# A change to a kernel

A Trainium2 kernel in raw Bass. Each change is traced through the code before it is run; then its result is given, and at the end why.

## The inputs

From the reference program:

~~~python
D_MODEL = 1024
BATCH = 1
SEQ = 512
DEPTH = 1
CHUNK = 64
Q_BLOCK = 128
FOX_HEADS = 8
FOX_HEAD_DIM = 64
FOX_WIDTH = FOX_HEADS * FOX_HEAD_DIM
DIFF_HEADS = 4
DIFF_HEAD_DIM = 64
DIFF_V_DIM = 2 * DIFF_HEAD_DIM
DIFF_WIDTH = DIFF_HEADS * DIFF_V_DIM
N_BRANCH = 2
IN_COLS = 3 * FOX_WIDTH + FOX_HEADS + 3 * DIFF_WIDTH + N_BRANCH * D_MODEL
N_GROUPS = 4
EXPERTS_PER_GROUP = 8
N_EXPERTS = N_GROUPS * EXPERTS_PER_GROUP
TOP_K_EXPERT = 2
D_EXPERT = D_MODEL // 2
MOE_BLOCK = 128
EPS = 1e-6
MIX_WIDTH = D_MODEL
NSA_WIDTH = MIX_WIDTH // 2
NSA_HEAD_DIM = 64
NSA_HEADS = NSA_WIDTH // NSA_HEAD_DIM
NSA_KV_HEADS = 2
NSA_GROUP = NSA_HEADS // NSA_KV_HEADS
NSA_KV_WIDTH = NSA_KV_HEADS * NSA_HEAD_DIM
CMP_STRIDE = 16
CMP_BLOCK = 2 * CMP_STRIDE
CMP_HIDDEN = 4 * NSA_HEAD_DIM
SEL_BLOCK = 64
N_SELECT = 16
WINDOW = 512
FORCED_SCORE = 1.0e4
MLSTM_WIDTH = MIX_WIDTH - NSA_WIDTH
MLSTM_HEADS = 4
MLSTM_V_DIM = MLSTM_WIDTH // MLSTM_HEADS
MLSTM_QK_DIM = MLSTM_V_DIM // 2
def setup_inputs(seed=0):
    out = dict(first_inputs(seed))
    for name, value in second_inputs(seed + 1).items():
        if name != "x":
            out[name + "_2"] = value
    return out
def setup_inputs(seed=0):
    import zlib
    import numpy as np
    out = dict(_drawn_inputs(seed))
    spreads = {}
    factors = {'lam_q1': 8.0,
     'g_subln': 2.99,
     'b_group': 6.534,
     'b_expert': 4.48,
     'g_final': 3.643,
     'cmp_pos_k_2': 64.0,
     'cmp_pos_v_2': 7.589,
     'conv_b_2': 6.98,
     'mlstm_norm_2': 3.799,
     'mix_norm_post_2': 3.595,
     'xattn_norm_pre_2': 4.37,
     'mem_norm_2': 2.757,
     'xattn_norm_post_2': 16.22,
     'ffn_norm_pre_2': 12.398,
     'ffn_norm_post_2': 24.637}
    for name, (base, spread) in spreads.items():
        noise = np.random.default_rng([zlib.crc32(name.encode()), seed]).standard_normal(out[name].shape)
        drawn = base * np.exp(spread * noise) if base else spread * noise
        out[name] = __import__('jax').numpy.asarray(drawn.astype(out[name].dtype))
    for name, factor in factors.items():
        out[name] = (out[name] * factor).astype(out[name].dtype)
    return out
~~~

## The kernel

This version passes the check below. Parts that the changes do not touch are left out, as marked.

~~~python
from contextlib import ExitStack
from itertools import chain
import numpy as np
import concourse.bass as bass
from concourse import mybir
F32 = mybir.dt.float32
FR = mybir.dt.float32r
U32 = mybir.dt.uint32
ALU = mybir.AluOpType
ACT = mybir.ActivationFunctionType
AX = mybir.AxisListType.X
NEG = -1.0e30
EPS = 1e-6
LAM_INIT = 0.8 - 0.6
CAP = 64
# ... lines 16 to 20 left out
PCOL = {}
# ... lines 22 to 46 left out
        self.table, self.live = {}, False
# ... lines 48 to 52 left out
            self.sems[name] = self.ctx.enter_context(self.nc.semaphore(name.replace(" ", "_")))
# ... lines 54 to 81 left out
def build(nc, io):
    with ExitStack() as ctx:
        S = Signals(nc, ctx)
# ... lines 85 to 100 left out
        tq = sb("tq", 1024)
        cells = sb("cells", 64)
# ... lines 103 to 112 left out
        def C(name, parts=128):
            a, b = CCOL[name]
            return con[0:parts, a:b]
        def Pm(name, i=None, parts=128):
            a, b = PCOL[name]
            return par[0:parts, a:b] if i is None else par[0:parts, a + i:a + i + 1]
# ... lines 119 to 124 left out
        def thirds(ap, k):
            return ap.rearrange("p (k n) -> p k n", k=k)
        ident, ones = C("ident"), C("ones")
# ... lines 128 to 135 left out
        CELL = [cells[:, 8 * i:8 * i + 8] for i in range(8)]
# ... lines 137 to 196 left out
        after = {n: moe_end + i for i, n in enumerate(("mk0", "nq", "cs", "mk1", "mqk", "ck", "wn", "mv", "cv"))}
# ... lines 198 to 257 left out
        NB1 = [[(carve(a + 1024 * m, 512), carve(a + 1024 * m + 512, 512)) for m in range(2)]
               for a in (10240, 4096, 6144, 4096)]
        SRF = [[carve((8192, 9216, 11264)[u % 3] + 512 * m if u != 2 else 6144 + 512 * m, 512) for m in range(2)]
# ... lines 261 to 268 left out
        diag = C("causal").rearrange("p (o n) -> p o n", o=1).broadcast_to([128, 4, 128])
# ... lines 270 to 277 left out
        def kchunks(n):
            return [(128 * j, 128) for j in range(n // 128)]
        def steps(n, lag1, lag2, norm_first=False):
            for s in range(n + lag2):
                if s < n:
                    yield "A", s
                if 1 <= s <= n and norm_first:
                    yield "N", s - 1
                if s < n:
                    yield "B", s
                if 1 <= s <= n and not norm_first:
                    yield "N", s - 1
                if lag1 <= s < n + lag1:
                    yield "C", s - lag1
                yield "beat", s
                if s >= lag2:
                    yield "E", s - lag2
        DIFF = [(h, i) for h in range(4) for i in range(4)]
        FOX = [(p, i) for p in range(4) for i in range(4)]
        NSA = [(p, i, br) for p in range(4) for i, br in [(None, 0)] + [(i, br) for i in range(4) for br in (1, 2)]]
        ML = [(h, i) for h in range(4) for i in range(4)]
        XA = [(h, i) for h in range(4) for i in range(4)]
        RING, BESIDE, ATTENTION = tuple(range(8)), (0, 1), tuple(range(2, 8))
        sub_gain, head_rs, heads_rs = small(1), small(4), cells[:, 48:64]
# ... lines 302 to 394 left out
        NSC = [sc_[:, 256 * i:256 * i + 256] for i in range(2)]
        NPT = [lentpart(1024 + 1024 * i, 1024) for i in range(2)]
        NCELL = [cells[:, 8 * i:8 * i + 8] for i in range(5)]
        cmax, cmask, crec = cells[:, 40:48], cells[:, 48:56], cells[:, 56:64]
        SR2 = [lentpart(512 * i, 512) for i in range(5)]
# ... lines 400 to 406 left out
        hc = [thirds(OT[:, 512 + 128 * kv:640 + 128 * kv], 2) for kv in range(2)]
        cw2 = thirds(OT[:, 1024:1280], 4)
        Usrc = [bass.AP(io["vd"].tensor, io["vd"].offset + 127 + 262144 * p, [[1023, 128], [131072, 2], [1, 896]])
# ... lines 410 to 415 stand in the diff
        mcol = sb("mcol", 32).rearrange("p (w t n) -> p w t n", w=2, t=4)
        wif = sb("wif", 64)[:, :]
        NB3 = [(carve(1024 * i, 512), carve(1024 * i + 512, 512)) for i in range(2)]
        ogT, mout = thirds(carve(2048, 2048), 4), thirds(carve(4096, 2048), 4)
        STACK = [(junk_r[:, 1024:1536], junk_r[:, 1536:2048], arena_r[:, 3584:4096]),
# ... lines 421 to 423 left out
        PT3 = [lentpart(2560 + 512 * i, 512) for i in range(3)]
# ... lines 425 to 440 left out
        def program(live):
            te, ve, se, ge, sp = (nc.tensor, nc.vector, nc.scalar, nc.gpsimd, nc.sync) if live else [Blank()] * 5
            pe_done, ve_done, se_done, ge_done, sp_done = (S.of(e) for e in ("pe", "ve", "se", "ge", "sp"))
            pe_at, ve_at, se_at, ge_at, sp_at = (S.sees(e) for e in ("pe", "ve", "se", "ge", "sp"))
            where, holder, held, turn, pool = {}, [None] * 8, set(), {}, [RING]
            def take(*key, hold=False, banks=None):
                banks = banks or pool[0]
                n = turn.get(banks, 0)
                while banks[n % len(banks)] in held:
                    n += 1
                turn[banks] = n + 1
                b = banks[n % len(banks)]
                if holder[b] is not None:
                    for w in pe_at(("free",) + holder[b]):
                        te.wait_ge(*w)
                holder[b], where[key] = key, b
                if hold:
                    held.add(b)
                return PS[b]
            def give(*key):
                held.discard(where[key])
            def bank(*key):
                return PS[where[key]]
            def mm(out, lhsT, rhs, start, stop):
                return te.matmul(out, lhsT, rhs, start=start, stop=stop)
# ... lines 466 to 471 left out
            def vstep(ins, *events):
                own[0] += 1
                ins.then_inc(*ve_done("vector step", ("vstep", own[0]), *events))
                for w in ve_at(("vstep", own[0])):
                    ve.wait_ge(*w)
# ... lines 477 to 514 left out
            def ve_lead_to(p):
                while led[0] <= p:
                    n = led[0]
                    led[0] += 1
                    e, ks, cs, last, _ = pieces[n]
# ... lines 520 to 524 left out
            def se_lead_to(p):
                while led[1] <= p:
                    n = led[1]
                    led[1] += 1
                    e, ks, cs, _, _ = pieces[n]
# ... lines 530 to 699 left out
                    it.then_inc(*pe_done("tiles turned", ("turned", nm, t, half)))
# ... lines 701 to 740 left out
                ve.tensor_tensor(thirds(gained(nm, t, half), 4), thirds(bank("norm", nm, t, half)[:, :], 4), gain,
                                 ALU.mult).then_inc(
                    *ve_done("tiles gained", ("gained", nm, t, half), ("free", "norm", nm, t, half)))
# ... lines 744 to 783 left out
            def pe_entry(nm, job, x, flips=(), tick=no_tick, stage=None):
                for half in range(2):
# ... lines 786 to 788 left out
                    for c in range(len(jobs[job]) * per_piece(job)):
# ... lines 790 to 792 left out
                        ms = slice(128 * m, 128 * m + 128)
# ... lines 794 to 814 left out
            def ve_softmax(key, scores, sc, cell, segs, neg=3):
                last = len(segs) - 1
                for j, (o, w_, tab) in enumerate(segs):
                    at = neg if j == last else neg + 1
                    it = ve.tensor_tensor_reduce(
                        out=sc[:, o:o + w_], in0=scores[:, o:o + w_], in1=tab, scale=-1.0,
                        scalar=-NEG if j == 0 else cell[:, neg + 1:neg + 2], op0=ALU.add, op1=ALU.min,
                        accum_out=cell[:, at:at + 1])
# ... lines 823 to 826 left out
            def se_softmax(key, sc, cell, n, neg=3, total=4):
                for w in se_at(("max",) + key):
                    se.wait_ge(*w)
                se.activation(sc[:, 0:n], sc[:, 0:n], ACT.Exp, bias=cell[:, neg:neg + 1], scale=-1.0,
                              accum_out=cell[:, total:total + 1]).then_inc(
                    *se_done("powers", ("exp",) + key))
            def pe_turn(key, sc, chunks):
                ps = take(*key)
                for w in pe_at(("norm",) + key):
                    te.wait_ge(*w)
                for n, (o, w_) in enumerate(chunks):
                    it = te.transpose(ps[0:w_, 128 * n:128 * n + 128], sc[:, o:o + w_], ident)
                it.then_inc(*pe_done("scores turned", ("turned",) + key))
            def se_turn(key, pt, chunks, freed):
                w_, m = chunks[0][1], 128 * len(chunks)
                for w in se_at(("turned",) + key, *freed):
                    se.wait_ge(*w)
                se.copy(pt[0:w_, 0:m], bank(*key)[0:w_, 0:m]).then_inc(
                    *se_done("turned copies", ("pt",) + key, ("free",) + key))
            def pe_head(h, key, what, hold=False):
                squares, roots = head_scratch[key][:, 0:512], head_scratch[key][:, 512:1024]
                if what == "mean":
# ... lines 849 to 853 left out
                    it.then_inc(*pe_done("means", ("headmean", key, h)))
                elif what == "spread":
# ... lines 856 to 858 left out
                    mm(ps[:, :], ones, roots, True, True).then_inc(*pe_done("means", ("headspread", key, h)))
            def se_head(h, key, what):
                if what == "mean":
                    for w in se_at(("headmean", key, h)):
                        se.wait_ge(*w)
                    se.activation(head_rs, bank("head", key, h)[:, 0:4], ACT.Sqrt, bias=eps_t,
                                  scale=1.0 / 128.0).then_inc(
                        *se_done("roots", ("headroot", key, h), ("free", "head", key, h)))
            def ve_head_table(h, key, roots):
                ve.tensor_tensor(thirds(head_scratch[key][:, 512:1024], 4),
                                 ident.rearrange("p (o n) -> p o n", o=1).broadcast_to([128, 4, 128]),
                                 roots.rearrange("p (k o) -> p k o", o=1).broadcast_to([128, 4, 128]),
                                 ALU.mult).then_inc(*ve_done("head roots", ("headroots", key, h)))
            def ve_head(h, key, what, gain):
                o2, j = (dout if key == "d" else mout)[:, h, :], head_scratch[key]
                if what == "square":
                    ve.tensor_tensor(j[:, 0:512], o2, o2, ALU.mult).then_inc(*ve_done("head squares", ("headsq", key, h)))
                elif what == "table":
                    for w in ve_at(("headroot", key, h)):
                        ve.wait_ge(*w)
                    vstep(ve.reciprocal(head_rs, head_rs))
                    ve_head_table(h, key, head_rs)
                elif what == "times":
                    for w in ve_at(("headspread", key, h)):
                        ve.wait_ge(*w)
                    vstep(ve.scalar_tensor_tensor(o2, bank("head spread", key, h)[:, :], gain, o2, ALU.mult, ALU.mult),
                          ("headed", key, h), ("free", "head spread", key, h))
            def se_logsig(z, tmp, key):
                sstep(se.activation(tmp, z, ACT.Abs))
                sstep(se.activation(tmp, tmp, ACT.Exp, scale=-1.0))
                se.activation(tmp, tmp, ACT.Ln, bias=1.0).then_inc(*se_done("logarithms", ("log", key)))
            def ve_logsig(dst, z, tmp, key):
# ... lines 891 to 893 left out
                vstep(ve.tensor_tensor(dst, dst, tmp, ALU.subtract))
            def sp_rows_out(kept_rows, rows_, event):
                for w in sp_at(event):
                    sp.wait_ge(*w)
                sp.dma_start(kept_rows, rows_).then_inc(*sp_done("rows stored", ("stored",) + event, by=16))
                for w in sp_at(("stored",) + event):
                    sp.wait_ge(*w)
            def sp_rows(key, hs, kept_rows, tabs, freed):
                for w in sp_at(*freed):
                    sp.wait_ge(*w)
                h, n = hs[0], len(hs)
                src = bass.AP(kept_rows.tensor, kept_rows[h:h + 1, :].offset, [[0, 128], [1024, n], [1, 512]])
# ... lines 906 to 915 stand in the diff
            def ve_low(src, hi, lo, key, c):
                for w in ve_at(("hi8", key, c)):
                    ve.wait_ge(*w)
                ve.tensor_tensor(lo, src, hi.bitcast(F32), ALU.subtract).then_inc(
                    *ve_done("tokens low", ("lo8", key, c)))
            def ge_low(src, hi, lo, key, c):
                for w in ge_at(("hi8", key, c)):
                    ge.wait_ge(*w)
                ge.tensor_tensor(lo, src, hi.bitcast(F32), ALU.subtract).then_inc(
                    *ge_done("tokens low by pool", ("lo8", key, c)))
# ... lines 926 to 936 left out
            def sp_start():
# ... lines 938 to 940 left out
                def first_weights(m):
                    view, src = entries[0]
                    ms = slice(256 * m, 256 * m + 256)
                    sp.dma_start(view(SLOT[place[0]])[:, :, ms], src[:, :, ms]).then_inc(
# ... lines 945 to 947 left out
                sp.dma_start(con[:, :], io["con"]).then_inc(*sp_done("constants", ("con",), by=16))
                sp.dma_start(par[:, :], io["par"]).then_inc(*sp_done("parameters", ("par",), by=16))
# ... lines 950 to 953 left out
                sp.dma_start(lamv[0:64, :], io["lam"]).then_inc(*sp_done("lambdas", ("lam",), by=16))
                sp.dma_start(wff, io["w_ff"]).then_inc(*sp_done("forget weights", ("wff",), by=16))
                sp.dma_start(oh, io["bucket"]).then_inc(*sp_done("buckets", ("oh",), by=16))
                sp.dma_start(rl, io["relT"]).then_inc(*sp_done("biases", ("rl",), by=16))
# ... lines 958 to 963 left out
                sp.dma_start(io["vd"].rearrange("h (a e) n -> (h a) e n", e=8),
                             vr.rearrange("p (o n) -> p o n", o=1).broadcast_to([128, 8, 1024])).then_inc(
# ... lines 966 to 973 left out
            def ve_start():
                ve.memset(eps_t, EPS).then_inc(*ve_done("vector step", ("eps",)))
# ... lines 976 to 1238 left out
                        ve.tensor_copy(heads_rs, bank("head", "d")[:, 0:16]).then_inc(
                            *ve_done("head means kept", ("head means", "d"), ("free", "head", "d")))
# ... lines 1241 to 1255 left out
            def se_gate(job, c):
# ... lines 1257 to 1259 left out
                se.activation(gate_place(job, c, c + 1)[:, 0, :], bank(job, c)[:, :], ACT.Sigmoid,
                              bias=Pm("b_gate", base + c)).then_inc(
                    *se_done("gates", ("gate", job, c), ("free", job, c)))
            def se_gate_later(job, c):
# ... lines 1264 to 1266 left out
                se.activation(gate_place(job, c, c + 1)[:, 0, :], bank(job, c)[:, :], ACT.Identity,
                              bias=Pm("b_gate", base + c)).then_inc(
# ... lines 1269 to 1315 left out
            def ve_fox():
# ... lines 1317 to 1320 left out
                for part, u in steps(16, 2, 3, True):
# ... lines 1322 to 1327 left out
                    cell = CELL[u % 6]
                    if part == "B":
                        for m in range(2):
                            tab, sc = NB1[p][m], SRF[u][m]
# ... lines 1332 to 1338 left out
                    elif part == "N":
# ... lines 1340 to 1342 left out
                        for m in range(2):
                            sc = SRF[u][m]
                            ve.tensor_scalar(sc[:, 0:n], sc[:, 0:n], cell[:, 6 + m:7 + m], None, ALU.mult).then_inc(
# ... lines 1346 to 1354 left out
            def se_fox():
# ... lines 1356 to 1359 left out
                for part, u in steps(16, 2, 3, True):
# ... lines 1361 to 1366 left out
                    if part == "B":
                        for m in range(2):
                            se_softmax(("fs", u, m), SRF[u][m], CELL[u % 6][:, m::2], n, 0, 2)
                    elif part == "C":
                        for m in range(2):
                            se_turn(("ft", u, m), PTF[u % 2][m], kchunks(n), [("mixed", "ft", u - 2)] if u > 1 else [])
                    elif part == "E" and i == 3 and p:
                        for w in se_at(("mixed", "ft", u)):
                            se.wait_ge(*w)
                        se.copy(fqT[:, p, :], bank("fo", p)[:, :]).then_inc(
                            *se_done("scalar copies", ("fout", p), ("free", "fo", p)))
                tick(True)
                go_on(beats)
                S.close("se", "fox")
# ... lines 1381 to 1387 stand in the diff
                two, k = (fox2, c) if c < 4 else (diff2, c - 4)
                return (fqT if c < 4 else dout)[:, k, :], two[0][:, k, :], two[1][:, k, :]
            O_ORDER = (4, 5, 6, 7, 0, 1, 2, 3)
# ... lines 1391 to 1396 left out
            def se_gates():
                for w in se_at(*S.ends("fox")):
                    se.wait_ge(*w)
                def high(c):
                    src, hi, _ = o_parts(c)
# ... lines 1402 to 1420 left out
            def ve_gates():
# ... lines 1422 to 1429 left out
                for half, which in BRANCHES:
                    def times(c):
# ... lines 1432 to 1441 left out
            def ge_gates():
                for w in ge_at(*S.ends("fox")):
                    ge.wait_ge(*w)
                for c in O_ORDER[1::2]:
                    ge_low(*o_parts(c), "O", c)
                for half in range(2):
                    for c in range(4 * half, 4 * half + 4):
                        for w in ge_at(("branch", "a", half, c % 4), ("branch", "b", half, c % 4)):
                            ge.wait_ge(*w)
# ... lines 1451 to 1706 left out
                        *([("free", "logit tiles", j)] if m else []))
# ... lines 1708 to 1769 left out
                vstep(ve.tensor_copy(cnt, counts[:, 4, :]), ("free", "ranks"))
# ... lines 1771 to 2086 left out
                        it.then_inc(*pe_done("tiles turned", ("turned", "mem", t, half)))
# ... lines 2088 to 2223 left out
                vstep(ve.tensor_copy(sx[0:CAP, :], bank("extra roots")[0:CAP, 0:2 * NXC]), ("free", "extra roots"))
# ... lines 2225 to 2493 left out
            def sp_project_nsa():
# ... lines 2495 to 2500 left out
                for p in range(2):
                    sp.dma_start(U[p], Usrc[p]).then_inc(*sp_done(f"position biases {p}", ("U", p), by=16))
# ... lines 2503 to 2507 left out
            def pe_project_nsa():
# ... lines 2509 to 2540 left out
                for t in range(4):
                    it = te.transpose(ps[:, 24 * (3 - t):24 * (3 - t) + 24], gsig[:, 128 * t:128 * t + 128], ident[0:24, 0:24])
                it.then_inc(*pe_done("scores turned", ("gat",)))
                ps = take("mcol")
                for w in pe_at(("mrows",)):
                    te.wait_ge(*w)
# ... lines 2547 to 2554 stand in the diff
                    ve.wait_ge(*w)
                ve_wall()
                walk_F(ve_lead, "nq", 512, ve_keep("nq", lambda c: nq[:, c, :], scale=0.125))
                def windows(kv):
                    pa0 = PCOL[("pos_k", "pos_v")[kv]][0]
                    pos = par[:, pa0:pa0 + 16].rearrange("p (j o) -> p j o", o=1).broadcast_to([128, 16, 31])
# ... lines 2561 to 2568 left out
                ve_lead(cs1)
                key_evacs(ve, ve_at, ve_done, 0, 2, kS)
                windows(0)
# ... lines 2572 to 2578 stand in the diff
                for kv in range(2):
                    for w in ve_at(("cmp2", kv)):
                        ve.wait_ge(*w)
                    ps = bank("cmp2", kv)
                    if kv == 0:
                        for g in range(2):
                            for r in range(2):
                                ve.tensor_copy(kCm[64 * r:64 * r + 64, g, 0:31], ps[0:64, 31 * g:31 * g + 31]).then_inc(
                                    *ve_done("vector copies", ("free", "cmp2", 0)))
                        S.close("ve", "nsa in")
                    else:
                        for i in range(4):
                            ve.tensor_copy(vC4[96 - 32 * i:127 - 32 * i, :, i, :], thirds(ps[0:31, 0:128], 2)).then_inc(
                                *ve_done("vector copies", ("compressed values",), ("free", "cmp2", 1)))
                for w in ve_at(("gat",)):
                    ve.wait_ge(*w)
                ve.tensor_copy(gat, thirds(bank("gat")[:, 0:96], 4)).then_inc(
# ... lines 2596 to 2601 stand in the diff
                for w in se_at(*S.ends("combine")):
                    se.wait_ge(*w)
                se_wall()
# ... lines 2605 to 2624 left out
                se.activation(mcol[:, 1, :, :], thirds(bank("mcol")[:, 16:32], 4), ACT.Exp).then_inc(
                    *se_done("powers", ("mcol1",), ("free", "mcol")))
            def se_conv(c):
                for w in se_at(("prod", "mqk", c), *([("conv", c - 1)] if c else [])):
                    se.wait_ge(*w)
                se.copy(cv[:, 3:515], bank("mqk", c)[:, :]).then_inc(
                    *se_done("scalar copies", ("cv", c), ("free", "mqk", c)))
            def se_conv_gate(c):
                for w in se_at(("conv", c)):
                    se.wait_ge(*w)
                se.activation(qk4[:, c, :], qk4[:, c, :], ACT.Silu, bias=Pm("conv_b", c)).then_inc(
# ... lines 2636 to 2641 left out
            def ve_conv(c):
                w0 = [par[:, wc + 4 * k + c:wc + 4 * k + c + 1] for k in range(4)]
                d = qk4[:, c, :]
# ... lines 2645 to 2649 left out
                        vstep(ve.scalar_tensor_tensor(d, cv[:, k:k + 512], w0[k], d, ALU.mult, ALU.add),
                              *([("conv", c)] if k == 3 else []))
                taps(1, 2)
# ... lines 2653 to 2678 stand in the diff
                n = len(NSA)
                for s in range(n + 3):
                    for part in order:
                        u = s - {"A": 0, "B": 0, "N": 1, "C": 2, "E": 3, "beat": 0}[part]
# ... lines 2683 to 2697 left out
            def pe_nsa():
# ... lines 2699 to 2702 left out
                for part, u in nsa_steps(("A", "C", "beat", "E")):
# ... lines 2704 to 2708 left out
                    if part == "A":
# ... lines 2710 to 2719 left out
                        it.then_inc(*pe_done("scores", ("ns", u)))
                    elif part == "C":
                        sc = nsa_scores(u)
                        for n, turns in enumerate(nsa_turns(u)):
# ... lines 2724 to 2728 left out
                            it.then_inc(*pe_done("scores turned", ("turned", "nt", u, n)))
                    elif part == "E":
# ... lines 2731 to 2734 left out
                        pt = NPT[u % 2]
# ... lines 2736 to 2753 left out
            def ve_compressed(u, part):
                p, _, _ = NSA[u]
                heads = nsa_scores(u)
                sc = thirds(NSC[p % 2], 8)[:, :, 0:31]
                def of_groups(a):
                    return a.rearrange("p (k o) -> p k o", o=1).broadcast_to([128, 8, 31])
                if part == "B":
                    for k in range(2):
                        base = U[p % 2][:, k, 31:32]
                        tab = bass.AP(base.tensor, base.offset, [base.ap[0], [128, 4], [16, 31]])
# ... lines 2764 to 2782 left out
            def ve_nsa():
# ... lines 2784 to 2789 left out
                for part, u in nsa_steps(("B", "N", "beat", "E")):
# ... lines 2791 to 2796 left out
                    cell, sc = NCELL[u % 5], nsa_scores(u)
# ... lines 2798 to 2829 left out
            def se_nsa():
# ... lines 2831 to 2833 left out
                for part, u in nsa_steps(("C", "B", "beat", "E")):
# ... lines 2835 to 2840 left out
                    cell, sc = NCELL[u % 5], nsa_scores(u)
                    if part == "B":
                        for w in se_at(("max", "ns", u)):
                            se.wait_ge(*w)
                        if br == 0:
                            rows8 = thirds(NSC[p % 2], 8)[:, :, 0:31]
                            se.activation(rows8, rows8, ACT.Exp).then_inc(*se_done("powers", ("exp", "ns", u)))
                        else:
                            for k in range(2):
                                it = se.activation(sc[k], sc[k], ACT.Exp, bias=cell[:, 2 + k:3 + k], scale=-1.0,
                                                   accum_out=cell[:, 4 + k:5 + k])
                            it.then_inc(*se_done("powers", ("exp", "ns", u)))
                    elif part == "C":
                        at = 0
                        for n, turns in enumerate(nsa_turns(u)):
# ... lines 2856 to 2858 left out
                            se.copy(NPT[u % 2][:, at:at + m], bank("nt", u, n)[:, 0:m]).then_inc(
                                *se_done("turned copies", ("pt", "nt", u, n), ("free", "nt", u, n)))
                            at += m
                    elif part == "E" and i == 3 and p % 2 and br == 2:
                        for w in se_at(("mixed", "nt", u)):
                            se.wait_ge(*w)
                        se.copy(nq[:, p, :], bank("no", p)[:, :]).then_inc(
# ... lines 2866 to 2868 left out
            def sp_nsa():
                sp_used_jobs("mqk")
                for p in (2, 3):
                    for w in sp_at(("max", "ns", 9 * (p - 2) + 8)):
                        sp.wait_ge(*w)
                    sp.dma_start(U[p % 2], Usrc[p]).then_inc(*sp_done(f"position biases {p % 2}", ("U", p), by=16))
                sp_used_jobs("mv")
                for h in range(2):
                    sp_rows("m", (h,), m_kept, NB3[h][0], [("max", "ns", 26)])
                sp_stack(0)
            def sp_ml():
                for w in sp_at(*S.ends("nsa")):
                    sp.wait_ge(*w)
                sp_stack(1)
                for h in (2, 3):
                    sp_rows("m", (h,), m_kept, NB3[h % 2][0], [("mw", 4 * (h - 2) + 3)])
                    sp_stack(h)
                sp_used_jobs("og")
# ... lines 2887 to 2897 stand in the diff
            def mix_part(c):
                return nq[:, c, :] if c < 4 else mout[:, c - 4, :], Hh[:, c, :], Hl[:, c, :]
            def pe_ml():
# ... lines 2901 to 2934 stand in the diff
                if what == "split":
                    for w in se_at(("prod", "og", 3)):
# ... lines 2937 to 2944 stand in the diff
                se.copy(ogT[:, c, :], bank("og", c)[:, :]).then_inc(*se_done("scalar copies", ("free", "og", c)))
            def se_ogates():
                for w in se_at(*[("free", "og", c) for c in range(4)]):
                    se.wait_ge(*w)
                se.activation(ogT, ogT, ACT.Sigmoid).then_inc(
                    *se_done("gates", *[("gate m", n) for n in range(4)]))
            def se_ml():
                beats = beside(se_lead, ("og", se_ogate, 4, 2))
# ... lines 2953 to 2968 stand in the diff
                            powers(15)
                        go(beats, ml_beats(u) + (u == 13))
                        if u in ML_STACKS:
# ... lines 2972 to 2989 stand in the diff
                            *se_done("scalar copies", ("mout", h), ("free", "mo", h)))
            def ge_ml():
                for h in range(4):
# ... lines 2993 to 2999 stand in the diff
            def ve_ml_side(what, k):
                if what == "gate":
                    for w in ve_at(("gate m", k)):
                        ve.wait_ge(*w)
                    ve.tensor_tensor(mout[:, k, :], mout[:, k, :], ogT[:, k, :], ALU.mult).then_inc(
                        *ve_done("gated", ("gated m", k)))
# ... lines 3006 to 3021 stand in the diff
                            ve_stack(ML_STACKS[u])
# ... lines 3023 to 3044 stand in the diff
                            *ve_done("vector copies", ("mout", h), ("free", "mo", h)))
            def sp_gain(nm, after):
                for w in sp_at(*after):
                    sp.wait_ge(*w)
                sp.dma_start(gpost, io[nm].partition_broadcast(128)).then_inc(
                    *sp_done("row gains", ("gain", nm), by=16))
# ... lines 3051 to 3060 left out
            def se_rows_square(job, nm, half, t):
                sq, _, _ = post_small[nm]
# ... lines 3063 to 3065 left out
                se.activation(scr[t % 2], bank(f"{job}{half}", t)[:, :], ACT.Square, accum_out=sq[:, m:m + 1]).then_inc(
# ... lines 3067 to 3072 left out
            def se_post(job, nm, tick):
                for half in range(2):
                    def square(t):
                        se_rows_square(job, nm, half, t)
                    walk_T(se_lead, f"{job}{half}", square, tick=tick)
            def ve_begin(nm):
# ... lines 3079 to 3081 left out
                ve.tensor_tensor(ss, sq[:, 0:4], sq[:, 4:8], ALU.add).then_inc(*ve_done("square sums", ("psum", nm)))
# ... lines 3083 to 3085 left out
            def se_begin(nm):
                _, ss, rs = post_small[nm]
                for w in se_at(("psum", nm)):
                    se.wait_ge(*w)
                se.activation(rs, ss, ACT.Sqrt, bias=eps_t, scale=1.0 / 1024.0).then_inc(
                    *se_done("roots", ("proot", nm)))
            def ve_finish(nm, y, t):
                _, _, rs = post_small[nm]
                ve.scalar_tensor_tensor(X3[:, t, :], y[:, t, :], rs[:, t:t + 1], X3[:, t, :], ALU.mult, ALU.add).then_inc(
                    *ve_done("x added", ("xplus", nm, t)))
            def ve_tile_bias(nm, a, b):
                sq, bias, _ = post_small[nm]
                for w in ve_at(*[("psq", nm, t) for t in range(a, b)]):
                    ve.wait_ge(*w)
                ve.tensor_scalar(bias[:, a:b], sq[:, a:b], 1.0 / 1024.0, EPS, ALU.mult, ALU.add).then_inc(
                    *ve_done("root biases", *[("pbias", nm, t) for t in range(a, b)]))
            def se_post_root(nm, t):
                sq, bias, rs = post_small[nm]
# ... lines 3104 to 3107 left out
            def ve_tile_finish(nm, y, t):
                _, _, rs = post_small[nm]
# ... lines 3110 to 3156 left out
            def se_wout():
                def high(c):
                    for w in se_at(("gated m", c - 4)):
                        se.wait_ge(*w)
                    src, hi, _ = mix_part(c)
# ... lines 3162 to 3685 left out
        S.table, S.live = S.fresh, True
# ... lines 3687 to 3779 left out
~~~

## The check

Each version is built for the chip and then run in the instruction-level simulator with its race detector on. The run must end, and the outputs must be finite and agree with the reference within bounds. A version can fail by a data race, a semaphore race, a deadlock, NaN or inf, wrong values, a read of memory that it has not written, or a refusal by the build. The simulator fills memory that was never written with NaN and refuses most reads of bytes that still belong to an earlier tile.

## Change 1, to the kernel above

~~~diff
--- before.py
+++ after.py
@@ -410,6 +410,10 @@
                 for p in range(4)]
         qk4, mv = thirds(OT[:, 0:2048], 4), thirds(OT[:, 2048:4096], 4)
         cv = tq[:, 0:515]
+        turned_causal = tq[:, 768:896]
+        turned_diag = turned_causal.rearrange("p (o n) -> p o n", o=1).broadcast_to([128, 4, 128])
+        head_floor = [cells[:, 4 * k:4 * k + 4] for k in range(4)]
+        head_var = cells[:, 16:20]
         r_a, r_b, r_c, r_d = (sr_[0:4, 512 * i:512 * i + 512] for i in range(4))
         r_m = junk[0:4, 0:512]
         r_z = zero_t[0:4, :].broadcast_to([4, 512])
@@ -906,10 +910,10 @@
                 dst = bass.AP(tabs.tensor, tabs.offset, [tabs.ap[0], [1024, n], [1, 512]])
                 sp.dma_start(dst, src).then_inc(
                     *sp_done(f"rows spread {h // n % 2}", *[("rowed", key, k) for k in hs], by=16))
-            def ge_row(key, h, tab):
-                for w in ge_at(("rowed", key, h)):
+            def ge_row(key, h, tab, mask, *ready):
+                for w in ge_at(("rowed", key, h), *ready):
                     ge.wait_ge(*w)
-                ge.tensor_tensor(thirds(tab[1], 4), thirds(tab[0], 4), diag, ALU.add).then_inc(
+                ge.tensor_tensor(thirds(tab[1], 4), thirds(tab[0], 4), mask, ALU.add).then_inc(
                     *ge_done("masked rows", ("masked", key, h)))
             def se_high(src, hi, key, c):
                 se.copy(hi, src).then_inc(*se_done("tokens high", ("hi8", key, c)))
@@ -1381,7 +1385,7 @@
             def ge_fox():
                 for p in range(4):
                     for m in range(2):
-                        ge_row("f", 2 * p + m, NB1[p][m])
+                        ge_row("f", 2 * p + m, NB1[p][m], diag)
                 S.close("ge", "fox")
             BRANCHES = [(half, which) for half in range(2) for which in "ba"]
             def o_parts(c):
@@ -2547,8 +2551,8 @@
                 for n in range(2):
                     for t in range(4):
                         it = te.transpose(ps[:, 16 * n + 4 * t:16 * n + 4 * t + 4],
-                                          (r_c, r_d)[n][:, 128 * t:128 * t + 128], ident[0:4, 0:4])
-                it.then_inc(*pe_done("scores turned", ("mcol",)))
+                                          (r_a, r_d)[n][:, 128 * t:128 * t + 128], ident[0:4, 0:4])
+                te.transpose(ps[:, 128:256], C("causal"), ident).then_inc(*pe_done("scores turned", ("mcol",)))
                 S.close("pe", "nsa in")
             def ve_project_nsa():
                 for w in ve_at(*S.ends("combine")):
@@ -2572,7 +2576,7 @@
                 key_evacs(ve, ve_at, ve_done, 0, 4, kW)
                 windows(1)
                 ve_gate_rows()
-                vstep(ve.tensor_copy(r_m, r_a), ("m row",))
+                vstep(ve.tensor_copy(r_m, r_c), ("m row",))
                 vstep(ve.memset(vC4, 0.0))
                 value_evacs(ve, ve_at, ve_done, 0)
                 ve_lead_to(jobs["mqk"][1])
@@ -2596,6 +2600,8 @@
                     *ve_done("vector copies", ("free", "gat")))
                 for w in ve_at(("mcol",)):
                     ve.wait_ge(*w)
+                ve.tensor_copy(turned_causal, bank("mcol")[:, 128:256]).then_inc(
+                    *ve_done("vector copies", ("turned causal",)))
                 ve.tensor_copy(mcol[:, 0, :, :], thirds(bank("mcol")[:, 0:16], 4)).then_inc(
                     *ve_done("vector copies", ("mcol0",), ("free", "mcol")))
             def se_project_nsa():
@@ -2653,26 +2659,26 @@
                 return lambda: taps(2, 4)
             def stack_rows(h):
                 mine, other = slice(64 * (h % 2), 64 * (h % 2) + 64), slice(64 - 64 * (h % 2), 128 - 64 * (h % 2))
-                return mine, other, qk4[mine, h // 2, :], qk4[mine, 2 + h // 2, :]
+                return mine, other, qk4[mine, 2 + h // 2, :], qk4[mine, h // 2, :]
             def se_stack(h):
-                mine, _, q, k = stack_rows(h)
-                se.copy(STACK[h][0][mine, :], q)
-                se.copy(STACK[h][1][mine, :], k).then_inc(*se_done("stacks high", ("stack high", h)))
+                mine, _, k, q = stack_rows(h)
+                se.copy(STACK[h][0][mine, :], k)
+                se.copy(STACK[h][1][mine, :], q).then_inc(*se_done("stacks high", ("stack high", h)))
             def ve_stack(h):
-                mine, other, q, k = stack_rows(h)
+                mine, other, k, q = stack_rows(h)
                 for w in ve_at(("stack high", h), *([("stored", "m row")] if h == 3 else [])):
                     ve.wait_ge(*w)
-                ve.tensor_tensor(STACK[h][2][mine, :], k, STACK[h][1][mine, :].bitcast(F32), ALU.subtract).then_inc(
+                ve.tensor_tensor(STACK[h][2][mine, :], q, STACK[h][1][mine, :].bitcast(F32), ALU.subtract).then_inc(
+                    *ve_done("stacks low", ("queries low", h)))
+                ve.tensor_tensor(STACK[h][0][other, :], k, STACK[h][0][mine, :].bitcast(F32), ALU.subtract).then_inc(
                     *ve_done("stacks low", ("keys low", h)))
-                ve.tensor_tensor(STACK[h][0][other, :], q, STACK[h][0][mine, :].bitcast(F32), ALU.subtract).then_inc(
-                    *ve_done("stacks low", ("queries low", h)))
             def sp_stack(h):
                 mine, other, _, _ = stack_rows(h)
-                for w in sp_at(("keys low", h), *([("keys twice", h - 1)] if h else [])):
+                for w in sp_at(("queries low", h), *([("queries twice", h - 1)] if h else [])):
                     sp.wait_ge(*w)
                 for k in (1, 2):
                     sp.dma_start(STACK[h][k][other, :].bitcast(F32), STACK[h][k][mine, :].bitcast(F32)).then_inc(
-                        *sp_done("keys twice", ("keys twice", h), by=16))
+                        *sp_done("queries twice", ("queries twice", h), by=16))
             def nsa_beats(s):
                 return 1 if s < 2 else int(s % 9 in (3, 5, 7, 8))
             def nsa_steps(order):
@@ -2887,11 +2893,11 @@
                 for w in sp_at(*S.ends("ml")):
                     sp.wait_ge(*w)
                 sp_load(lent_back)
-            ML_SIDE = {8: [("square", 0)], 9: [("mean", 0)], 10: [("table", 0)], 11: [("spread", 0)],
-                       12: [("times", 0), ("square", 1)], 13: [("mean", 1)],
-                       14: [("table", 1), ("split", 0)], 15: [("spread", 1), ("split", 1)],
-                       16: [("times", 1), ("square", 2), ("split", 2)], 17: [("mean", 2), ("split", 3)],
-                       18: [("table", 2)], 19: [("spread", 2)]}
+            ML_SIDE = {6: [("square", 0)], 7: [("mean", 0)], 8: [("table", 0)], 9: [("spread", 0)],
+                       10: [("times", 0), ("square", 1)], 11: [("mean", 1)],
+                       12: [("table", 1), ("split", 0)], 13: [("spread", 1), ("split", 1)],
+                       14: [("times", 1), ("square", 2), ("split", 2)], 15: [("mean", 2), ("split", 3)],
+                       16: [("table", 2)], 17: [("spread", 2)]}
             ML_STACKS = {0: 1, 3: 2, 7: 3}
             def ml_beats(s):
                 return share(8, 13, s)
@@ -2901,34 +2907,36 @@
                 beats = beats_F("og", H2, 8, banks=BESIDE)
                 for w in pe_at(*kept("mv", 8)):
                     te.wait_ge(*w)
-                for part, u in steps(16, 3, 4):
+                sums = take("weight sums", hold=True)
+                for part, u in steps(16, 1, 2):
                     if part == "beat":
                         go(beats, ml_beats(u))
                         for what, k in ML_SIDE.get(u, []):
                             pe_head(k, "m", what)
                         continue
-                    h, i = ML[u]
-                    n = 128 * (i + 1)
+                    h, j = ML[u]
+                    o, n = 128 * j, 512 - 128 * j
                     if part == "A":
                         ps = take("ms", u)
-                        for w in pe_at(("queries low", h), ("keys twice", h)):
+                        for w in pe_at(("keys low", h), ("queries twice", h)):
                             te.wait_ge(*w)
-                        q, k_hi, k_lo = STACK[h]
-                        q = q[:, 128 * i:128 * i + 128]
-                        mm(ps[:, 0:n], q, k_hi[:, 0:n], True, False)
-                        mm(ps[:, 0:n], q, k_lo[:, 0:n], False, True).then_inc(*pe_done("scores", ("ms", u)))
-                    elif part == "C":
-                        pe_turn(("mt", u), SR2[u % 5], kchunks(n))
+                        k, q_hi, q_lo = STACK[h]
+                        k = k[:, o:o + 128]
+                        mm(ps[:, 0:n], k, q_hi[:, o:512], True, False)
+                        mm(ps[:, 0:n], k, q_lo[:, o:512], False, True).then_inc(*pe_done("scores", ("ms", u)))
                     elif part == "E":
-                        ps = take("mo", h, hold=True) if i == 0 else bank("mo", h)
-                        for w in pe_at(("pt", "mt", u)):
+                        ps = take("mo", h, hold=True) if j == 0 else bank("mo", h)
+                        for w in pe_at(("weighted", u)):
                             te.wait_ge(*w)
-                        for j in range(i + 1):
-                            it = mm(ps[:, 128 * i:128 * i + 128], mv[:, j, 128 * h:128 * h + 128],
-                                    PT3[u % 3][:, 128 * j:128 * j + 128], j == 0, j == i)
-                        it.then_inc(*pe_done("values mixed", ("mixed", "mt", u)))
-                        if i == 3:
+                        sc = SR2[u % 5]
+                        for i in range(j, 4):
+                            mm(sums[:, 4 * h + i:4 * h + i + 1], sc[:, 128 * (i - j):128 * (i - j) + 128], ones[:, 0:1],
+                               i == j == 0, i == j == 3)
+                        mm(ps[:, o:512], mv[:, j, 128 * h:128 * h + 128], sc[:, 0:n], j == 0, j == 3).then_inc(
+                            *pe_done("values mixed", ("mixed", "mt", u)))
+                        if j == 3:
                             give("mo", h)
+                give("weight sums")
                 pool[0] = RING
                 turn[RING] = 7
             def se_ml_side(what, k):
@@ -2937,8 +2945,10 @@
                         se.wait_ge(*w)
                     src, hi, _ = mix_part(k)
                     se_high(src, hi, "mix", k)
-                else:
-                    se_head(k, "m", what)
+                elif what == "mean":
+                    for w in se_at(("head variance", k)):
+                        se.wait_ge(*w)
+                    se.activation(head_rs, head_var, ACT.Sqrt).then_inc(*se_done("roots", ("headroot", "m", k)))
             def se_ogate(c):
                 for w in se_at(("prod", "og", c)):
                     se.wait_ge(*w)
@@ -2953,16 +2963,16 @@
                 for w in se_at(*S.ends("nsa")):
                     se.wait_ge(*w)
                 def powers(u):
-                    h, i = ML[u]
-                    n = 128 * (i + 1)
+                    h, j = ML[u]
+                    o, n = 128 * j, 512 - 128 * j
                     tab, sc = NB3[h % 2], SR2[u % 5]
-                    for w in se_at(("masked", "m", h), *([("turned", "mt", u - 5)] if u > 4 else [])):
+                    for w in se_at(("masked", "m", h), *([("mixed", "mt", u - 5)] if u > 4 else [])):
                         se.wait_ge(*w)
-                    if i:
-                        se.activation(sc[:, 0:128 * i], tab[0][:, 0:128 * i], ACT.Exp, bias=mcol[:, 0, i, h:h + 1])
-                    se.activation(sc[:, 128 * i:n], tab[1][:, 128 * i:n], ACT.Exp,
-                                  bias=mcol[:, 0, i, h:h + 1]).then_inc(*se_done("powers", ("mw", u)))
-                for part, u in steps(16, 3, 4):
+                    if j < 3:
+                        se.activation(sc[:, 128:n], tab[0][:, o + 128:512], ACT.Exp, bias=mcol[:, 0, j, h:h + 1])
+                    se.activation(sc[:, 0:128], tab[1][:, o:o + 128], ACT.Exp,
+                                  bias=mcol[:, 0, j, h:h + 1]).then_inc(*se_done("powers", ("mw", u)))
+                for part, u in steps(16, 1, 2):
                     if part == "beat":
                         if u == 13:
                             powers(14)
@@ -2972,18 +2982,14 @@
                             se_stack(ML_STACKS[u])
                         for what, k in ML_SIDE.get(u, []):
                             se_ml_side(what, k)
-                        if u == 18:
+                        if u == 16:
                             se_ogates()
                         continue
-                    h, i = ML[u]
-                    n = 128 * (i + 1)
-                    tab, sc = NB3[h % 2], SR2[u % 5]
+                    h, j = ML[u]
                     if part == "B":
                         if u < 14:
                             powers(u)
-                    elif part == "C":
-                        se_turn(("mt", u), PT3[u % 3], kchunks(n), [("mixed", "mt", u - 3)] if u > 2 else [])
-                    elif part == "E" and i == 3 and h % 2 == 1:
+                    elif part == "E" and j == 3 and h % 2 == 1:
                         for w in se_at(("mixed", "mt", u)):
                             se.wait_ge(*w)
                         se.copy(mout[:, h, :], bank("mo", h)[:, :]).then_inc(
@@ -2993,7 +2999,7 @@
                     if h == 1:
                         for w in ge_at(*S.ends("nsa")):
                             ge.wait_ge(*w)
-                    ge_row("m", h, NB3[h % 2])
+                    ge_row("m", h, NB3[h % 2], turned_diag, ("turned causal",))
                 for c in (1, 3):
                     ge_low(*mix_part(c), "mix", c)
                 S.close("ge", "ml")
@@ -3006,16 +3012,29 @@
                 elif what == "split":
                     if k % 2 == 0:
                         ve_low(*mix_part(k), "mix", k)
+                elif what == "square":
+                    for w in ve_at(("mout", k), ("mixed", "mt", 4 * k + 3)):
+                        ve.wait_ge(*w)
+                    ve_head(k, "m", what, Pm("mlstm_norm", k))
+                    floor, least = head_floor[k], mcol[:, 1, :, k:k + 1].rearrange("p t o -> p (t o)")
+                    vstep(ve.tensor_copy(floor, bank("weight sums")[:, 4 * k:4 * k + 4]),
+                          *([("free", "weight sums")] if k == 3 else []))
+                    vstep(ve.scalar_tensor_tensor(floor, floor, -1.0, floor, ALU.mult, ALU.max))
+                    vstep(ve.tensor_tensor(floor, floor, least, ALU.max))
+                    vstep(ve.scalar_tensor_tensor(floor, floor, EPS, floor, ALU.mult, ALU.mult))
+                elif what == "mean":
+                    for w in ve_at(("headmean", "m", k)):
+                        ve.wait_ge(*w)
+                    ve.scalar_tensor_tensor(head_var, bank("head", "m", k)[:, 0:4], 1.0 / 128.0, head_floor[k], ALU.mult,
+                                            ALU.add).then_inc(
+                        *ve_done("head variances", ("head variance", k), ("free", "head", "m", k)))
                 else:
-                    if what == "square":
-                        for w in ve_at(("mout", k)):
-                            ve.wait_ge(*w)
                     ve_head(k, "m", what, Pm("mlstm_norm", k))
             def ve_ml():
                 beats = beside(ve_lead, ("og", lambda c: None, 4, 2))
                 for w in ve_at(*S.ends("nsa"), ("mcol1",)):
                     ve.wait_ge(*w)
-                for part, u in steps(16, 3, 4):
+                for part, u in steps(16, 1, 2):
                     if part == "beat":
                         go(beats, ml_beats(u) + (u == 13))
                         if u in ML_STACKS:
@@ -3023,22 +3042,15 @@
                         for what, k in ML_SIDE.get(u, []):
                             ve_ml_side(what, k)
                         continue
-                    h, i = ML[u]
-                    n = 128 * (i + 1)
-                    cell, sc = CELL[u % 8], SR2[u % 5]
+                    h, j = ML[u]
+                    n, sc = 512 - 128 * j, SR2[u % 5]
                     if part == "B":
                         for w in ve_at(("ms", u), ("mw", u)):
                             ve.wait_ge(*w)
-                        vstep(ve.tensor_tensor_reduce(out=sc[:, 0:n], in0=bank("ms", u)[:, 0:n], in1=sc[:, 0:n],
-                                                      scale=0.125, scalar=0.0, op0=ALU.mult, op1=ALU.add,
-                                                      accum_out=cell[:, 0:1]), ("free", "ms", u))
-                        vstep(ve.tensor_scalar(cell[:, 1:2], cell[:, 0:1], -1.0, None, ALU.mult))
-                        vstep(ve.tensor_tensor(cell[:, 1:2], cell[:, 0:1], cell[:, 1:2], ALU.max))
-                        vstep(ve.tensor_tensor(cell[:, 1:2], cell[:, 1:2], mcol[:, 1, i, h:h + 1], ALU.max))
-                        vstep(ve.reciprocal(cell[:, 2:3], cell[:, 1:2]))
-                        ve.tensor_scalar(sc[:, 0:n], sc[:, 0:n], cell[:, 2:3], None, ALU.mult).then_inc(
-                            *ve_done("normalized", ("norm", "mt", u)))
-                    elif part == "E" and i == 3 and h % 2 == 0:
+                        ve.scalar_tensor_tensor(sc[:, 0:n], bank("ms", u)[:, 0:n], 0.125, sc[:, 0:n], ALU.mult,
+                                                ALU.mult).then_inc(
+                            *ve_done("scores weighted", ("weighted", u), ("free", "ms", u)))
+                    elif part == "E" and j == 3 and h % 2 == 0:
                         for w in ve_at(("mixed", "mt", u)):
                             ve.wait_ge(*w)
                         ve.tensor_copy(mout[:, h, :], bank("mo", h)[:, :]).then_inc(
~~~

### Trace

1. The hunks in order.
- Names: `turned_causal` is `tq[:, 768:896]`, `head_floor` is cells 0:16, `head_var` is cells 16:20.
- `ge_row` takes a mask and extra waits; `ge_fox` passes `diag`.
- `mcol` bank: columns 0:16 now come from `r_a`, and columns 128:256 hold a transposed causal mask.
- `r_m` copies `r_c`. DVE copies the turned mask out.
- The stack swaps queries and keys, with events renamed.
- `ML_SIDE` moves two beats earlier.
- `pe_ml`: lag 1/2, transposed scores, no turn, a held "weight sums" bank, and `mo` accumulated over j.
- `se_ml`: `powers` transposed, root from `head_var`.
- `ge_ml`: new mask.
- `ve_ml`: "square" and "mean" compute a floor and a variance; B is a single multiply.

2. Is the new arithmetic right? The old result was num/d with d = max(|sum|, exp term), then a root of mean + EPS. Scaling by d gives num / sqrt(mean(num²) + EPS·d²). The new lines take max(-floor, floor), then the max with `least`, then floor·EPS·floor. `head_var` is mean/128 plus that floor, and Sqrt is taken without a bias. The algebra agrees.

3. Are tile shapes consistent? For u=0, j=0, o=0, n=512: `k[:, 0:128]` against `q_hi[:, 0:512]` gives keys on partitions and queries along the free axis. For j=3, n=128. `powers` fills `sc[:, 0:128]` from the masked row and `sc[:, 128:n]` from `tab[0][:, o+128:512]` when j<3. The mask is causal transposed, so it keeps key ≤ query. Query i of the sums reads `sc[:, 128*(i-j):...]`, which is the right slice. Shapes close.

4. Do the accumulation flags survive sharing one bank? `i == j == 0` is true once per head. That matmul clears the bank's written bits but not its data, as the Trainium skill's PSUM page states. For head 0, columns 1..3 at j=0 find clear bits and overwrite; at j=1 columns 1..3 add; at j=3 only column 3 adds. Head 1's clear at u=4 finds head 0 finished, and its data remain. For `mo`, j=0 writes 512 columns with start and later j add on `o:512`. The flags are right.

5. Is `sc` reused safely? `powers(u)` waits on `("mixed","mt",u-5)`, which is incremented by the `mo` matmul after the sums matmuls. MATMULs complete in program order by the TensorE page, so both readers are covered. `powers(14)` and `powers(15)` at beat 13 wait on mixed 9 and 10, which PE issues at s=11 and 12. No cycle.

6. Does the shifted side work deadlock? Square 0 at beat 6 needs `mout` 0, which DVE writes at s=5 (E, u=3). PE mean 0 at beat 7 needs the squares of beat 6; DVE then makes `head variance`; ACT makes the root; DVE uses it at beat 8. Split 0 at beat 12 needs `prod og 3`. On its name `share(8, 13, s)` spends eight beats over s=0..12, and PE spends the beat before the side work. The definition of `share` is left out; nothing printed forms a cycle.

7. Who writes the turned mask before Pool reads it? `te.transpose(ps[:, 128:256], C("causal"), ident)` carries `("mcol",)`, DVE waits on it and increments `("turned causal",)`, and `ge_row` for "m" waits on that. `cv` ends at column 515, below 768. Other users of `tq` are left out. The ACT read of `mcol` columns 16:32 has its wait left out, so its order against DVE cannot be judged.

8. Stack renames: `sp_stack` waits on `("queries low", h)` before duplicating slots 1 and 2, and PE waits on `keys low` plus `queries twice`. ACT writes slots 0 and 1 before `stack high`. Each event has its producer, so the handoff closes. `head_var` is rewritten only after DVE's table step has waited on the previous root, so that cell is safe too.

9. Is the "weight sums" bank ever read while TensorE writes it? It is taken once, `sums = take("weight sums", hold=True)`, and written by every E from u=0 to u=15. DVE reads it in "square": `ve.tensor_copy(floor, bank("weight sums")[:, 4 * k:4 * k + 4])`, for k=0 at beat 6. DVE first waits on `("mixed","mt",3)`, so head 0's writes (PE at s=5) are ordered before the read.

10. Does anything hold PE's next write behind that read? At s=6 PE does A for u=6, waiting on its score bank, `keys low` 1 and `queries twice` 1; then the beats; its side item is "square", for which `pe_head` does nothing. Then E for u=4 waits on `("weighted", 4)`, which DVE incremented at s=4, and writes `sums[:, 4:8]` on all 128 partitions. `("free", "weight sums")` is incremented only at k == 3, and PE does not consult it inside the loop.

11. Could PE's later side item supply the order? At beat 7 `pe_head` mean 0 should wait on `headsq`, but `ve_head(k, "m", "square")` increments that before the copy from the sums bank, and E for u=4 is earlier anyway. So the DVE read of columns 0:4 and the TensorE writes of columns 4:8 are unordered, in one bank and in all four quadrants. Heads 1 and 2 repeat this at beats 10 and 14, against E for u=8 and u=12. Bytes are disjoint, but the PSUM page says a TensorE write against a VectorE read in one bank × quadrant collides at disjoint columns too, with wrong data for the reader.

12. Is it likely to overlap? After E of u=3, PE runs two score matmuls of 256 columns and perhaps a projection beat before the sums of u=4. DVE waits on `ms` 6, runs its multiply, squares the head and then copies. The two are close in time, with no semaphore between them.

13. The values, flags, slot reuse and events hold on the printed lines. The one unclosed access is DVE reading the held sums bank while TensorE fills the next head's columns of that bank. The forecast is a PSUM bank conflict reported as a race; the remaining doubt is whether disjoint columns are flagged.

Verdict before the run: it fails with a data race (chance of passing: 40 in 100).

### Result

The version failed with a data race.

~~~text
PsumBankConflict: PSUM bank conflict (core 0): PE WRITE(ps6) and the earlier DVE READ(ps6) both use PSUM bank 6, partitions 0-31, and nothing orders them: the earlier instruction is DVE instruction #1384 and engine PE is only synchronized with DVE instructions through #1381.
Prior Instruction I-14211 : DVE TensorCopy out=[dt.float32@cells_set:[[64, 128], [1, 4]]] in=[dt.float32@ps6_set:[[512, 128], [1, 4]]]  update:S[vector_step]++1
Current Instruction I-8223 :  PE Matmult wait:S[scores_weighted]>=5 out=[dt.float32@ps6_set+4:[[512, 128], [1, 1]]] in=[dt.float32@con_set+256:[[384, 128], [1, 1]], dt.float32@arenaf_set+2048:[[16448, 128], [1, 128]]] start_tensor_calc=True stop_tensor_calc=False tile_size=(128, 128) tile_position=(0, 0) 
~~~

## Trying a fix

Steps 10 and 11 found this: PE's Matmult on `ps6_set+4` waits only on `scores_weighted` >= 5, so u=4, while DVE's TensorCopy #1384 reads columns 0:4; PE has seen DVE through #1381. PE needs an event from each head's copy before the next head's sums.

~~~diff
--- before.py
+++ after.py
@@ -2929,4 +2929,7 @@
                         for w in pe_at(("weighted", u)):
                             te.wait_ge(*w)
+                        if h and j == 0:
+                            for w in pe_at(("sums kept", h - 1)):
+                                te.wait_ge(*w)
                         sc = SR2[u % 5]
                         for i in range(j, 4):
@@ -3019,5 +3022,5 @@
                     floor, least = head_floor[k], mcol[:, 1, :, k:k + 1].rearrange("p t o -> p (t o)")
                     vstep(ve.tensor_copy(floor, bank("weight sums")[:, 4 * k:4 * k + 4]),
-                          *([("free", "weight sums")] if k == 3 else []))
+                          ("free", "weight sums") if k == 3 else ("sums kept", k))
                     vstep(ve.scalar_tensor_tensor(floor, floor, -1.0, floor, ALU.mult, ALU.max))
                     vstep(ve.tensor_tensor(floor, floor, least, ALU.max))
~~~

The copies for heads 0, 1 and 2 stand at beats 6, 10 and 14; the new waits stand in E of the same steps, after PE has issued the scores and side work DVE needs, so the printed lines form no cycle. Head 3's copy still frees the bank. Remaining risks are a left-out weight lead that makes DVE wait on a later PE beat, and a fault in the unprinted tail that handles head 3. Chance of passing: 77 in 100.

The patched version passed the check.

The run confirms that no conflict remains on the shared bank for any head; the patched version was not run on a chip. The patch cures the fault: a wait on each earlier head's copy now stands before the first sums matmul of heads 1, 2 and 3. It gives up the overlap of that copy with PE's next sums and value matmuls. The change's transposed scores and single held bank stay.

## Why change 1 failed

The deciding rule is on the Trainium skill's PSUM page: two engines may not touch one bank × quadrant unordered, even at disjoint columns. Before the change this loop's printed lines shared no bank this way: DVE summed each row into SBUF through `accum_out=cell[:, 0:1]`, and `take` made PE wait for the free event of a bank's last holder. A held bank passes through `take` once, so that wait guards none of the later heads' writes. A chip is exposed too: by that page a TensorE write overlapping a VectorE read can give the reader wrong data. Whether these two overlap in time there is not run.

The trace in hindsight. Steps 9 to 11 decided it, and they hold. The result settles step 13's doubt: disjoint columns of one bank are flagged. The same conflict for heads 1 and 2, at beats 10 and 14, does not stand in the printed message; the patched version orders those too. Step 6 rested on the left-out `share`, step 7 on left-out users of `tq` and a left-out ACT wait, and step 11 on the left-out wait in `pe_head`; the patched version keeps those parts and passes in the simulator.

To carry over. When partial results of successive groups are packed into one held PSUM bank and another engine reads each group as it ends, check that the next group's first matmul is ordered after that read, directly or through another event, because disjoint columns of one bank × quadrant do not separate the accesses.
